# A change to a kernel

A Trainium2 kernel in raw Bass. Each change is traced through the code before it is run; then its result is given, and at the end why.

## The inputs

From the reference program:

~~~python
D_MODEL = 1024
BATCH = 1
SEQ = 256
DEPTH = 1
DEC_BATCH = 8
DEC_SEQ = 4
PAST_LEN = 1024
PAGE_SIZE = 128
MIX_W = D_MODEL
POOL_W = MIX_W // 2
POOL_WINDOWS = (2, 4, 8, 16)
N_POOL_GROUPS = 4
POOL_GW = POOL_W // N_POOL_GROUPS
POOL_STATE = 15
ATT_W = MIX_W - POOL_W
HEAD_DIM = 128
N_HEADS = ATT_W // HEAD_DIM
IDX_HEADS = 8
IDX_DIM = 64
TOPK_MAX = 256
ROPE_THETA = 10000.0
Q_BLOCK = 128
N_KEYS = 128
N_EXPERTS = N_KEYS * N_KEYS
PEER_HEADS = 8
PEER_TOPK = 16
PEER_QDIM = 256
PEER_HALF = PEER_QDIM // 2
PEER_BLOCK = 128
EPS = 1e-6
SPLIT_SIZES = (POOL_W, N_HEADS * HEAD_DIM, HEAD_DIM, HEAD_DIM, IDX_HEADS * IDX_DIM, IDX_DIM, IDX_HEADS)
IN_W = POOL_W + N_HEADS * HEAD_DIM + 2 * HEAD_DIM + IDX_HEADS * IDX_DIM + IDX_DIM + IDX_HEADS
kernel_name = "hybrid_pool_dsa_peer_step"
_drawn_inputs = setup_inputs
def setup_inputs(seed: int = 0) -> dict:
    key = jax.random.key(seed)
    ks = jax.random.split(key, 24)
    f32 = jnp.float32
    n_pages = PAST_LEN // PAGE_SIZE
    n_used = DEC_BATCH * n_pages
    n_pool = (n_used * 5 + 3) // 4
    nrm = lambda k, shape, s: jax.random.normal(k, shape, f32) * s
    perm = jax.random.permutation(ks[0], n_pool)[:n_used]
    return {
        "x_prompt": nrm(ks[1], (BATCH, SEQ, D_MODEL), 1.0),
        "x_sample": nrm(ks[2], (DEC_BATCH, DEC_SEQ, D_MODEL), 1.0),
        "cache_k": nrm(ks[3], (DEPTH, n_pool, PAGE_SIZE, HEAD_DIM), 1.0),
        "cache_v": nrm(ks[4], (DEPTH, n_pool, PAGE_SIZE, HEAD_DIM), 1.0),
        "cache_ik": nrm(ks[5], (DEPTH, n_pool, PAGE_SIZE, IDX_DIM), 1.0),
        "state_pool": nrm(ks[6], (DEPTH, DEC_BATCH, POOL_STATE, POOL_W), 1.0),
        "page_table": perm.reshape(DEC_BATCH, n_pages).astype(jnp.int32),
        "norm1_g": 1.0 + nrm(ks[7], (DEPTH, D_MODEL), 0.02),
        "w_in": nrm(ks[8], (DEPTH, D_MODEL, IN_W), D_MODEL ** -0.5),
        "q_norm_g": 1.0 + nrm(ks[9], (DEPTH, HEAD_DIM), 0.02),
        "k_norm_g": 1.0 + nrm(ks[10], (DEPTH, HEAD_DIM), 0.02),
        "w_pool": nrm(ks[11], (DEPTH, N_POOL_GROUPS, POOL_GW, POOL_GW), POOL_GW ** -0.5),
        "pool_scale": 1.0 + nrm(ks[12], (DEPTH, POOL_W), 0.1),
        "w_o": nrm(ks[13], (DEPTH, MIX_W, D_MODEL), MIX_W ** -0.5),
        "norm2_g": 1.0 + nrm(ks[14], (DEPTH, D_MODEL), 0.02),
        "w_pq": nrm(ks[15], (DEPTH, D_MODEL, PEER_HEADS * PEER_QDIM), D_MODEL ** -0.5),
        "sub_keys": nrm(ks[16], (DEPTH, PEER_HEADS, 2, N_KEYS, PEER_HALF), PEER_HALF ** -0.5),
        "expert_u": nrm(ks[17], (DEPTH, N_EXPERTS, D_MODEL), D_MODEL ** -0.5),
        "expert_v": nrm(ks[18], (DEPTH, N_EXPERTS, D_MODEL), 0.35),
    }
def setup_inputs(seed=0):
    import zlib
    import numpy as np
    out = dict(_drawn_inputs(seed))
    spreads = {}
    factors = {'q_norm_g': 5.968, 'norm2_g': 2.8}
    for name, (base, spread) in spreads.items():
        noise = np.random.default_rng([zlib.crc32(name.encode()), seed]).standard_normal(out[name].shape)
        drawn = base * np.exp(spread * noise) if base else spread * noise
        out[name] = __import__('jax').numpy.asarray(drawn.astype(out[name].dtype))
    for name, factor in factors.items():
        out[name] = (out[name] * factor).astype(out[name].dtype)
    return out
~~~

## The kernel

This version passes the check below. Parts that the changes do not touch are left out, as marked.

~~~python
from contextlib import ExitStack
import numpy as np
import concourse.bass as bass
from concourse import mybir
ALU = mybir.AluOpType
ACT = mybir.ActivationFunctionType
AX = mybir.AxisListType.X
F32 = mybir.dt.float32
F32R = mybir.dt.float32r
BF16 = mybir.dt.bfloat16
I32 = mybir.dt.int32
U32 = mybir.dt.uint32
P = 128
BANK = 512
# ... lines 15 to 19 left out
def shape_constants(SEQ, DB, DS, PAST, NH, HD, IH, ID, NST):
    NT = SEQ + DB * DS
# ... lines 22 to 48 left out
    fold = np.zeros((DB * DS, DB // 4, P), np.float32)
    own = np.zeros((P, DB // 4, DB), np.float32)
    for g in range(DB // 4):
        for j in range(4):
            for h in range(IH):
                for s in range(DS):
                    row = 32 * j + h * DS + s
                    fold[(4 * g + j) * DS + s, g, row] = 1.0
                    own[row, g, 4 * g + j] = 1.0
    iota = np.tile(np.arange(P, dtype=np.float32)[None], (P, 1))
    return dict(c_rope=rope, c_band=band, c_band_state=band_state, c_band_new=band_new, c_causal=causal,
                c_causal_new=causal_new, c_fold=fold, c_own=own, c_ident=np.eye(P, dtype=np.float32), c_iota=iota)
class Named(dict):
    def __init__(self, nc, ctx):
        self.nc, self.ctx = nc, ctx
    def __missing__(self, name):
        self[name] = self.ctx.enter_context(self.nc.semaphore(name))
        return self[name]
# ... lines 67 to 73 stand in the diff
    DS = k_sample.shape[2]
    D = x_t.shape[0] * x_t.shape[1]
    HD, PAGE = cache_kt.shape[2:]
    ID = cache_ikt.shape[2]
# ... lines 78 to 81 left out
    NH = (D - PW) // HD
    NK = keys_t.shape[2]
# ... lines 84 to 88 left out
    KC = D // P
    NS = DB * DS
    NT = SEQ + NS
# ... lines 92 to 106 left out
    psum = ctx.enter_context(nc.psum_tensor("psum", [P, 8, BANK], F32))
    base = (nc.sbuf_base + 63) // 64 * 64
    WORDS = (nc.sbuf_usable_end // 4) - base // 4 - 8
    high = [0]
    def at(name, off, shape, dt=F32):
        n = int(np.prod(shape[1:])) * (2 if dt == BF16 else 4)
        assert off * 4 + n <= WORDS * 4, (name, off, n, WORDS)
        high[0] = max(high[0], off * 4 + n)
        return nc.alloc_sbuf_tensor_at(name, shape, dt, offset=base + off * 4)
    cur = [0]
# ... lines 117 to 121 left out
    ident = take("ident", [P, P])
    iota16 = take("iota16", [P, P], BF16)
    gains = take("gains", [P, 2 * KC + NG])
    NU = NK
# ... lines 126 to 130 left out
    F0 = cur[0]
# ... lines 132 to 139 left out
    cur[0] = W0
# ... lines 141 to 143 left out
    band_state = take("band_state", [DB * NST, NG, NS])
    band_new = take("band_new", [NS, NG, NS])
# ... lines 146 to 153 left out
    diag0 = take("diag0", [P, IH, P])
    assert cur[0] <= W0 + DB * NPG * HD <= W0 + 3 * KC * ZQ
    cur[0] = W0 + DB * NPG * HD
    SLICES = 4
# ... lines 158 to 163 stand in the diff
    prob_p = take("prob_p", [P, NH, SEQ])
    sr_s = at("sr_s", cur[0], [P, 4, NK])
    probT = take("probT", [P, NPG, P])
# ... lines 167 to 169 left out
    cur[0] = Z0
# ... lines 171 to 173 left out
    iqT = at("iqT", A1, [P, IH // 2, SEQ])
    ikT_p = at("ikT_p", A1 + IH // 2 * SEQ, [P, SEQ])
    sq2 = at("sq2", A1, [P, KC, NT])
    h2 = take("h2", [P, KC, NT])
    xT = take("xT", [P, KC, NT])
    D0 = cur[0]
    dT = take("dT", [P, NG, NT])
    assert cur[0] <= F0 + NK * NT
    cur[0] = F0 + NK * NT
# ... lines 183 to 193 left out
    cur[0] = F0 + NK * NT + 8 * D
# ... lines 195 to 206 left out
    cur[0] = F0 + NK * NT + 10 * D
# ... lines 208 to 214 left out
    cur[0] = F0 + NK * NT + 10 * D + 2 * KC * NT
# ... lines 216 to 222 left out
    cur[0] = T0
# ... lines 224 to 228 left out
    cur[0] = Z0 + 2 * RSLOTS * NK
# ... lines 230 to 233 left out
    cur[0] = D0
# ... lines 235 to 237 left out
    assert cur[0] <= F0 + NK * NT
    cur[0] = F0
    RING = 4
    store = take("store", [P, NU, NT])
    w_raw = at("w_raw", cur[0], [P, RING, KC, P])
# ... lines 243 to 255 stand in the diff
    sum_ps = psum[:, 0, 3 * P + 3 * RH:3 * P + 6 * RH].rearrange("p (t h) -> p t h", t=3)
# ... lines 257 to 263 stand in the diff
    def bc(ap, axis, n):
        a = ap.unsqueeze(axis)
# ... lines 266 to 272 stand in the diff
    K_POOL = DB * NPG - K_SP
    UNITS = ((0, 2), (0, 3), (0, 1), (1, 2), (1, 3), (1, 1), (0, 0), (1, 0))
    CHUNKS = (0, 2, 4, 6, 1, 3, 5, 7)
# ... lines 276 to 280 left out
    G_STEPS = NT // NB
    G_END = G_AT + G_STEPS
    LAST = 2 * NU
    assert G_AT % RING == 0 and G_END % RING == 0 and G_END <= NU - RING
    v_rows = expert_v.rearrange("a (n p) d -> (a n) p d", p=P)
    gain_loads = [(pages[0:1, :], page_table.rearrange("b n -> (b n)").unsqueeze(0)), (gains[:, :], gain_cols)]
    early_loads = [
        (rope[0:NS, 2, :], c_rope[SEQ:NT, :]), (rope[:, 0:2, :], c_rope[0:SEQ, :].rearrange("(t p) c -> p t c", p=P)),
# ... lines 289 to 298 left out
    def page_loads(eng, first, cache, dst, width, sem, pages_n):
        with eng.Fori(0, pages_n // 4) as i:
            pg = [eng.value_load(pages[0:1, bass.ds(4 * i + (first + u), 1)], min_val=0, max_val=NPOOL - 1)
                  for u in range(4)]
            for u in range(4):
                eng.dma_start(dst[:, bass.ds((4 * i + (first + u)) * width, width)],
                              cache[0, bass.ds(pg[u], 1), :, :].rearrange("a p d -> (a p) d")).then_inc(sem, 16)
    def ik_loads(eng, first, n, sem="ik_in"):
        page_loads(eng, first, cache_ikt, ikT[:].rearrange("p b k -> p (b k)"), PAGE, S[sem], n)
# ... lines 308 to 314 left out
    with nc.Block() as block:
        @block.sync
        def _(sp):
            for k in range(0, KC, 2):
                sp.dma_start(xT[:, k:k + 2, :], x_t[:, k:k + 2, :]).then_inc(S[f"x_in{k // 2}"], 16)
            sp.dma_start(ident[:], c_ident).then_inc(S["ident_in"], 16)
# ... lines 321 to 326 left out
            sp.dma_start(pool_sample[0, :, 0:NST - DS, :], state_pool[0, :, DS:NST, :]).then_inc(S["out_done"], 16)
# ... lines 328 to 371 left out
            sp.dma_start(pool_prompt[0, 0], z[P - NST:P, 1, 0:PW]).then_inc(S["rows_out"], 16)
# ... lines 373 to 384 left out
            def load_u(row, slot):
                sp.dma_start(w_raw[:, slot], expert_ut[bass.ds(row, 1)].rearrange("a p c j -> p (a c) j")
                             ).then_inc(w_in_ring[slot], 16)
            def load_v(row, slot):
                sp.dma_start(w_raw[:, slot].rearrange("p c j -> p (c j)"),
                             v_rows[bass.ds(row, 1)].rearrange("a p d -> (a p) d")).then_inc(w_in_ring[slot], 16)
# ... lines 391 to 395 left out
            for n in range(FRONT):
                sp.wait_ge(S["prod_done"], n + 1)
                load_u(n + RING, n % RING)
                if n % 3 == 1 and n < 9:
# ... lines 400 to 407 stand in the diff
                    load_u(RING * m + s, s)
            with sp.Fori(0, NU // RING) as m:
                for s in range(RING):
# ... lines 411 to 420 stand in the diff
                n = in_.shape[0]
                return pe.transpose(out, in_, ident[0:n, 0:n])
            pe.wait_ge(S["ones_set"], 1)
# ... lines 424 to 433 left out
            def z_prompt(i, first=0, last=KC):
                if i >= 4 and first == 0:
                    pe.wait_ge(S["zp_copied"], i - 3)
                for k in range(first, last):
# ... lines 438 to 440 left out
            for k in range(KC):
                pe.wait_ge(S["hT_ready"], k + 1)
                pe.wait_ge(S[f"w_in_in{k}"], 32)
                for j in range(4):
                    mm = pe.matmul(psum[32 * j:32 * j + 32, 0, 0:ZQ], hT[:, k, SEQ:NT],
                                   w_cols(j, k), start=(k == 0), stop=(k == KC - 1),
                                   tile_position=(0, 32 * j), skip_group_check=True)
# ... lines 448 to 453 left out
            def scores_s(g, q, keys, new, banks):
                for lo, w, bank in ((0, BANK, banks[0]), (BANK, BANK, banks[1]), (PAST, DS, banks[2])):
                    for j in range(4):
                        k = new(4 * g + j) if lo == PAST else keys(4 * g + j)[:, lo:lo + w]
                        mm = pe.matmul(psum[32 * j:32 * j + 32, bank, 0:w],
                                       q[:, 4 * g + j].rearrange("p h s -> p (h s)"), k, start=True, stop=True,
                                       skip_group_check=True, tile_position=(0, 32 * j))
# ... lines 461 to 472 left out
            tr(psum[:, 3, c0 + NH * n:c0 + (NH + 1) * n], z[0:n, 2, O_K:O_K + HD]).then_inc(S["heads_s_psum"], 1)
# ... lines 474 to 512 left out
            def prompt_idx(t):
# ... lines 514 to 516 left out
                for h in range(IH // 2):
                    for half in range(2):
                        rows = slice(ID * half, ID * (half + 1))
# ... lines 520 to 552 left out
            for g in range(NG):
# ... lines 554 to 557 left out
                pe.matmul(psum[:, bank, 0:REACH], z[:, 0, cols], band0[:, g, :], start=True, stop=False,
                          skip_group_check=True)
                pe.matmul(psum[:, bank, P:SEQ], z[:, 1, cols], band1[:, g, :], start=False, stop=True,
                          skip_group_check=True)
# ... lines 562 to 582 left out
            def wo_first(q):
                slice_in(q)
                for a in range(2):
                    c = CHUNKS[2 * q + a]
                    for k in range(4):
                        mm = pe.matmul(wo_bank(c), w_slice[:, q].rearrange("p (a k) j -> p a k j", a=2)[:, a, k, :],
                                       catT[:, k, 0:SEQ], start=(k == 0 and c % 2 == 0), stop=False,
                                       skip_group_check=True)
# ... lines 591 to 659 left out
            def sample_probs(g):
                pe.wait_ge(S["pnew_ready"], g + 1)
# ... lines 662 to 665 left out
                tr(psum[0:NS, 6 + g, P:2 * P], pnew[:, g, :]).then_inc(S["sT_psum"], 1)
            def sample_values(g):
                pe.wait_ge(S["v_in"], 16 * DB * NPG)
                pe.wait_ge(S["sT_copied"], g + 1)
                for n in range(-1, NPG):
                    for j in range(4):
                        rows = slice(32 * j, 32 * j + 32)
                        a, b = ((pnewT[:, g, rows], z[0:NS, 2, O_V:O_V + HD]) if n < 0 else
                                ((probT_s, probT)[g][:, n, rows], v_cache[:, 4 * g + j, n, :]))
                        mm = pe.matmul(psum[rows, 6 + g, 0:HD], a, b, start=(n < 0), stop=(n == NPG - 1),
                                       tile_position=(0, 32 * j), skip_group_check=True)
                mm.then_inc(S["ys_psum"], 1)
            def sample_heads():
                for g in range(2):
                    pe.wait_ge(S["ys_rows_copied"], g + 1)
                    tr(psum[:, 2 + g, 0:P], ys_rows[:, g, :]).then_inc(S["ysT_psum"], 1)
            def sample_wo():
                pe.wait_ge(S["w_o_in"], 16 * KC)
                pe.wait_ge(S["ys_copied"], 2)
                for k in range(KC):
                    for j in range(4):
                        mm = pe.matmul(psum[32 * j:32 * j + 32, 6, 0:2 * P], catT[:, k, SEQ:NT],
                                       w_o_sb[:, 4 * (k // 4) + j, :, k % 4, :], start=(k == 0), stop=(k == KC - 1),
                                       tile_position=(0, 32 * j), skip_group_check=True)
# ... lines 690 to 730 left out
            def rq_s(i):
# ... lines 732 to 735 left out
                for k in range(KC):
                    for j in range(4):
                        mm = pe.matmul(psum[32 * j:32 * j + 32, 6, 0:P], h2[:, k, SEQ:NT], w_slice[:, j, k, :],
                                       start=(k == 0), stop=(k == KC - 1), tile_position=(0, 32 * j),
                                       skip_group_check=True)
                mm.then_inc(S["rq_s_psum"], 1)
            def rq_s_t(i):
# ... lines 743 to 745 left out
                tr(psum[:, 7, 0:P], q_rows[:, i % 2, :]).then_inc(S["q_tr_psum"], 1)
            def rs_s(i):
                pe.wait_ge(S["q_tr_copied"], i + 1)
                for j in range(4):
                    mm = pe.matmul(psum[32 * i:32 * i + 32, 0, j * NK:(j + 1) * NK],
                                   q_tr[:, i % 2, 32 * j:32 * j + 32], keysT[:, 4 * i + j, :], start=True, stop=True,
                                   skip_group_check=True, tile_position=(0, 32 * i))
                mm.then_inc(S["rs_s_psum"], 1)
            def prod_u(s, n, free=True):
                pe.wait_ge(S["w_hi_ready"], n + 1)
                pe.wait_ge(S["w_lo_ready"], n + 1)
                if free:
                    pe.wait_ge(S["act_free"], n - 3)
                i = 0
                for c in range(KC):
                    for a, b in ((w_hi, h_hi), (w_hi, h_lo), (w_lo, h_hi)):
# ... lines 762 to 764 left out
                mm.then_inc(S["prod_done"], 1)
            def spread(s, k, free=True):
                pe.wait_ge(S["hot_ready"], k + 1)
                if free:
                    pe.wait_ge(S["g_done"], k - 1)
                for b in range(NB):
# ... lines 771 to 776 stand in the diff
                if n == 2:
                    pe.wait_ge(S["rs_copied"], 4)
                prod_u(n % RING, n, n >= RING)
                if n < 12 and n % 3 == 1:
                    rq_s(n // 3)
                if n < 12 and n % 3 == 2:
# ... lines 783 to 791 stand in the diff
                for a in range(3):
                    mm = tr(psum[0:m, SLOT_BANKS[t], a * P:(a + 1) * P],
                            slots[:, t, a].rearrange("p h k -> p (h k)")[:, 0:m])
                mm.then_inc(S["slots_psum"], 1)
            with pe.Fori(SLOTS_AT // RING, G_AT // RING) as m:
# ... lines 797 to 802 left out
            with pe.Fori(G_AT // RING + 1, G_END // RING) as m:
                for s in range(RING):
                    prod_u(s, RING * m + s)
                    spread(s, RING * m + (s - G_AT))
            with pe.Fori(G_END // RING, NU // RING) as m:
                for s in range(RING):
                    prod_u(s, RING * m + s)
            def prod_v(s, v, first=False, last=False):
                pe.wait_ge(S["w_hi_ready"], v + (NU + 1))
# ... lines 812 to 826 stand in the diff
                    mm.then_inc(S["prod_done"], 1)
            for s in range(RING):
                prod_v(s, s, first=(s == 0))
            with pe.Fori(1, NU // RING - 1) as m:
                for s in range(RING):
                    prod_v(s, RING * m + s)
            for s in range(RING):
                prod_v(s, NU - RING + s, last=(s == RING - 1))
        @block.scalar
        def _(act):
            def copy(out, in_):
                return act.activation(out, in_, ACT.Copy)
            for c in range(KC):
                act.wait_ge(S[f"x_in{c // 2}"], 16)
                act.activation(sq[:, c, :], xT[:, c, :], ACT.Square).then_inc(S["sq_ready"], 1)
# ... lines 842 to 849 left out
            def copy_z(i):
                t, j = UNITS[i]
                act.wait_ge(S["zp_done"], i + 1)
                copy(z[:, t, ZQ * j:ZQ * (j + 1)], psum[:, 4 + (i + 1) % 4, 0:ZQ]).then_inc(S["zp_copied"], 1)
# ... lines 854 to 857 left out
            def copy_heads(t):
# ... lines 859 to 864 left out
                copy(qkT[:, 0:NH, cols], psum[:, 0, :].rearrange("p (h t) -> p h t", h=NH)).then_inc(S["heads_copied"], 1)
# ... lines 866 to 880 left out
            copy(w_fold[:].rearrange("p a b -> p (a b)"), psum[:, 2, 0:2 * NS]).then_inc(S["w_fold_copied"], 1)
# ... lines 882 to 887 left out
            copy(score_s[:, PAST:KEYS], psum[0:NS, 2, 0:DS]).then_inc(S["score_s_copied"], 1)
# ... lines 889 to 892 left out
            def idx_relu(t):
                act.wait_ge(S["idx_psum"], t + 1)
                out = (rel_p0, rel_p1)[t][:].rearrange("p h k -> p (h k)")
                rows = (psum[:, 5:7, :], psum[:, 0:4, :])[t].rearrange("p a b -> p (a b)")
                act.activation(out, rows, ACT.Relu).then_inc(S["idx_relu"], 1)
# ... lines 898 to 901 left out
            for g in range(NG):
                act.wait_ge(S["pool_d_psum"], g + 1)
                copy(dT[:, g, :], psum[:, 4 + (g + 1) % 4, 0:NT]).then_inc(S["pool_d_copied"], 1)
# ... lines 905 to 936 left out
            for i, c in enumerate(CHUNKS):
                act.wait_ge(S["x1_prompt"], i + 1)
                act.activation(sq2[:, c, 0:SEQ], xT[:, c, 0:SEQ], ACT.Square).then_inc(S["sq2_ready"], 1)
            act.wait_ge(S["rstd2_half"], 1)
            act.activation(rstd_a[:, 0:SEQ], rstd_b[:, 0:SEQ], ACT.Sqrt).then_inc(S["rstd2_root"], 1)
            def copy_log(g):
# ... lines 943 to 945 left out
                copy(log_s[:, g, PAST:KEYS], psum[:, few, 0:DS]).then_inc(S["log_s_copied"], 1)
            def split_w(s, q, n, free=True):
                act.wait_ge(w_in_ring[s], 16 * q)
                if free:
                    act.wait_ge(S["prod_done"], n - 3)
                copy(w_hi[:, s], w_raw[:, s]).then_inc(S["w_hi_ready"], 1)
            def copy_q(r):
# ... lines 953 to 955 left out
                copy(q_ring[:, r % 2, :], psum[:, r % 2, 0:SEQ]).then_inc(S["rq_copied"], 1)
# ... lines 957 to 960 left out
            def copy_sT(g):
# ... lines 962 to 964 left out
                copy(pnewT[:, g, :], psum[0:NS, 6 + g, P:2 * P]).then_inc(S["sT_copied"], 1)
# ... lines 966 to 970 left out
            copy(h_hi[:, :, 0:SEQ], h2[:, :, 0:SEQ]).then_inc(S["h_hi_p"], 1)
# ... lines 972 to 988 left out
            for g in range(2):
                act.wait_ge(S["ys_psum"], g + 1)
                copy(ys_rows[:, g, :], psum[:, 6 + g, 0:HD]).then_inc(S["ys_rows_copied"], 1)
# ... lines 992 to 999 left out
            copy(wo_rows[:].rearrange("p a b -> p (a b)"), psum[:, 6, 0:2 * P]).then_inc(S["wo_rows_copied"], 1)
            act.wait_ge(S["x1_ready"], 1)
            act.activation(sq2[:, :, SEQ:NT], xT[:, :, SEQ:NT], ACT.Square).then_inc(S["sq2_s_ready"], 1)
# ... lines 1003 to 1007 left out
            copy(h_hi[:, :, SEQ:NT], h2[:, :, SEQ:NT]).then_inc(S["h_hi_s"], 1)
# ... lines 1009 to 1014 left out
            def ahead(m, s, free=True):
                n = RING * m + s
                act.wait_ge(S["prod_done"], n + 1)
                act.activation(store[:, bass.ds(n, 1)].rearrange("p a t -> p (a t)"), psum[:, 2 + s, 0:NT], ACT.Gelu
                               ).then_inc(S["act_free"], 1)
                next_w(s, m, n, free)
            def gated(m, s, done=NT):
                n = RING * m + s
                act.wait_ge(S["prod_done"], n + 1)
                a = act.activation(psum[:, 2 + s, 0:done], psum[:, 2 + s, 0:done], ACT.Gelu)
                if done < NT:
                    a = act.activation(store[:, n, done:NT], psum[:, 2 + s, done:NT], ACT.Gelu)
                a.then_inc(S["act_ready"], 1)
                next_w(s, m, n)
            for n in range(FRONT):
                ahead(n // RING, n % RING, n > 0)
                if n < 12 and n % 3 == 1:
# ... lines 1032 to 1035 left out
                    copy(q_rows[:, i % 2, :], psum[:, 6, 0:P]).then_inc(S["rq_s_copied"], 1)
                if n < 12 and n % 3 == 2:
                    i = n // 3
                    act.wait_ge(S["q_tr_psum"], i + 1)
# ... lines 1040 to 1045 stand in the diff
            with act.Fori(FRONT // RING, EXP_AT // RING) as m:
                for s in range(RING):
                    ahead(m, s)
            act.wait_ge(S["rexp_in"], 3)
# ... lines 1050 to 1054 left out
            with act.Fori(EXP_AT // RING, SLOTS_AT // RING) as m:
                for s in range(RING):
                    ahead(m, s)
            for t in range(3):
                act.wait_ge(S["slots_psum"], t + 1)
                if t < 2:
                    for i, dst in enumerate((iT, jT, wT)):
                        a = copy(dst[:, t * P:(t + 1) * P], psum[:, SLOT_BANKS[t], i * P:(i + 1) * P])
                else:
                    for j in range(4):
                        for i, dst in enumerate((iT, jT, wT)):
                            a = copy(dst[32 * j:32 * j + 32, SEQ:NT],
                                     psum[0:32, SLOT_BANKS[t], i * P + 32 * j:i * P + 32 * j + 32])
                a.then_inc(S["slots_copied"], 1)
            with act.Fori(SLOTS_AT // RING, G_AT // RING) as m:
                for s in range(RING):
                    ahead(m, s)
            for k in range(G_STEPS):
                gated((G_AT + k) // RING, k % RING, weighed(k))
            with act.Fori(G_END // RING, NU // RING - 1) as m:
                for s in range(RING):
                    gated(m, s)
# ... lines 1077 to 1083 stand in the diff
                if s >= 2:
                    act.wait_ge(S["g_done"], G_STEPS)
                    high_ag(s - 2, s - 2, False)
            act.wait_ge(S["act_free"], NU)
            for s in range(RING):
                high_ag((s + 2) % RING, s + 2, s >= 2)
                next_w(s, NU // RING, NU + s)
            with act.Fori(1, NU // RING - 1) as m:
                for s in range(RING):
                    high_ag((s + 2) % RING, RING * m + (s + 2))
                    next_w(s, m + NU // RING, RING * m + (NU + s))
            m = NU // RING - 1
            for s in range(RING):
                if s < 2:
                    high_ag((s + 2) % RING, RING * m + s + 2)
                if s < 1:
                    next_w(s, m + NU // RING, RING * m + NU + s)
        @block.gpsimd
        def _(pool):
# ... lines 1103 to 1115 left out
            for i, t in enumerate(ORDER):
# ... lines 1117 to 1135 left out
                if i == 0:
                    pool.wait_ge(S["idx_rope_done"], 1)
                    for g in range(2):
                        pool.tensor_tensor(fold_iw[:, g, :].rearrange("t (j h s) -> t j h s", j=4, s=DS),
                                           fold[:, g, :].rearrange("t (j h s) -> t j h s", j=4, s=DS),
                                           iw[0:NS, 2, :].unsqueeze(1).unsqueeze(3).to_broadcast([NS, 4, IH, DS]),
                                           ALU.mult).then_inc(S["fold_iw_ready"], 1)
            def k_loads(first, n):
                page_loads(pool, first, cache_kt, kT[:].rearrange("p b k -> p (b k)"), PAGE, S["k_in_pool"], n)
# ... lines 1145 to 1147 left out
            pool.tensor_tensor(diag0[:], bc(ident[:], 1, IH), bc(iw[:, 0, :], 2, P), ALU.mult
                               ).then_inc(S["diag_ready"], 1)
            pool.tensor_tensor(diag1[:], bc(ident[:], 1, IH), bc(iw[:, 1, :], 2, P), ALU.mult
# ... lines 1151 to 1153 left out
            def v_loads(first, n):
                page_loads(pool, first, cache_v, v_cache[:].rearrange("p b n d -> p (b n d)"), HD, S["v_in"], n)
            pool.wait_ge(S["pool_y_psum"], NG)
            v_loads(0, V_FIRST)
# ... lines 1158 to 1163 stand in the diff
                pool.wait_ge(S["w_hi_ready"], n + 1)
                pool.tensor_tensor(w_lo[:, s], w_raw[:, s], w_hi[:, s].bitcast(F32), ALU.subtract
                                   ).then_inc(S["w_lo_ready"], 1)
            low_w(0, 0)
            pool.wait_ge(S["h_hi_s"], 1)
            pool.tensor_tensor(h_lo[:, :, SEQ:NT], h2[:, :, SEQ:NT], h_hi[:, :, SEQ:NT].bitcast(F32), ALU.subtract
                               ).then_inc(S["h_lo_s"], 1)
            low_w(1, 1)
            low_w(2, 2)
            low_w(3, 3)
            with pool.Fori(1, LAST // RING) as m:
                for s in range(RING):
                    low_w(s, RING * m + s)
        @block.vector
        def _(dve):
            steps = [0]
            def settle(ins):
                steps[0] += 1
                ins.then_inc(S["dve_step"], 1)
                dve.wait_ge(S["dve_step"], steps[0])
            def inverse_mean(out, in_, n, half):
                settle(dve.tensor_scalar(out, in_, 1.0 / n, EPS, ALU.mult, ALU.add))
                dve.reciprocal(out, out).then_inc(half, 1)
            dve.wait_ge(S["ssq_done"], 1)
            inverse_mean(rstd_b[:, :], psum[:, 4, 0:NT], D, S["rstd_half"])
# ... lines 1189 to 1192 left out
            for c in range(KC):
                dve.scalar_tensor_tensor(hT[:, c, :], xT[:, c, :], gains[:, c:c + 1], rstd_a[:, :], ALU.mult,
                                         ALU.mult).then_inc(S["hT_ready"], 1)
            def rope_qk(i):
# ... lines 1197 to 1218 left out
                dve.tensor_tensor(x[:, :, 1], tmp[2], tmp[3], ALU.add).then_inc(S["rope_done"], 1)
# ... lines 1220 to 1231 left out
            def max_p(t):
                dve.wait_ge(S["log_p_psum"], t + 1)
                rows = (psum[:, 2, :].rearrange("p (h k) -> p h k", h=NH) if t == 0 else
# ... lines 1235 to 1260 left out
            def add_wo(i):
                c = CHUNKS[i]
                dve.wait_ge(S["wo_psum"], i + 1)
                dve.tensor_tensor(xT[:, c, 0:SEQ], xT[:, c, 0:SEQ], psum[:, 4 + c // 2, (c % 2) * SEQ:(c % 2 + 1) * SEQ],
                                  ALU.add).then_inc(S["x1_prompt"], 1)
# ... lines 1266 to 1286 left out
            dve.scalar_tensor_tensor(bias_s[:, PAST:KEYS], work_s[:, PAST:KEYS], NEG, causal_new[:, :], ALU.mult,
                                     ALU.add).then_inc(S["bias_s_ready"], 1)
# ... lines 1289 to 1297 left out
            for g in range(2):
# ... lines 1299 to 1301 left out
                dve.tensor_tensor(pnew[:, g, :].rearrange("p (b s) -> p b s", b=DB), bc(own[:, g, :], 2, DS),
                                  bc(log_s[:, g, PAST:KEYS], 1, DB), ALU.mult).then_inc(S["pnew_ready"], 1)
# ... lines 1304 to 1388 left out
            def hots(k):
                token = slice(NB * k, NB * (k + 1))
# ... lines 1391 to 1394 left out
                dve.tensor_tensor(eq_ps, bc(iota_ps, 1, NB), bc(iT[:, token], 2, NU), ALU.is_equal
# ... lines 1396 to 1398 left out
                dve.tensor_tensor(i_hot[:, k % 2], eq_ps, bc(wT[:, token], 2, NU), ALU.mult
                                  ).then_inc(S["hot_ready"], 1)
            def gate(s, n, steps, done=NT):
                dve.wait_ge(S["act_ready"], n - (G_AT - 1))
                dve.wait_ge(S["g_done"], steps)
                row = store[:, bass.ds(n, 1)].rearrange("p a t -> p (a t)")[:, 0:done]
                dve.tensor_tensor(row, psum[:, 2 + s, 0:done], row, ALU.mult).then_inc(S["act_free"], 1)
            def weigh(k):
                n = G_AT + k
# ... lines 1408 to 1414 stand in the diff
                dve.tensor_tensor(part[:, 0:n], g[:, 0:n], part[:, 0:n], ALU.mult).then_inc(S["g_done"], 1)
            hots(0)
            for k in range(G_STEPS):
                n = G_AT + k
                if k + 1 < G_STEPS:
# ... lines 1420 to 1423 left out
            gate(RING - 1, G_END - 1, G_STEPS)
            with dve.Fori(G_END // RING, NU // RING - 1) as m:
                for s in range(RING):
                    gate(s, RING * m + s, G_STEPS)
            def low_ag(s, v, free=True):
# ... lines 1429 to 1437 stand in the diff
                    low_ag(s - 2, s - 2, False)
            for s in range(2, RING):
                low_ag(s, s)
# ... lines 1441 to 1451 stand in the diff
    import concourse.bacc as bacc
    from concourse.bass_utils import run_bass_kernel_spmd
    nc = bacc.Bacc("TRN2", target_bir_lowering=False, num_devices=1)
    a = {n: np.ascontiguousarray(inputs[n]) for n in _INS}
    SEQ, D = inputs["x_prompt"].shape[1:]
    DB, DS, _ = inputs["x_sample"].shape
    _, _, PAGE, HD = inputs["cache_k"].shape
    ID = inputs["cache_ik"].shape[3]
    NST, PW = a["state_pool"].shape[2:]
    NH = (D - PW) // HD
    IH = (inputs["w_in"].shape[2] - PW - NH * HD - 2 * HD - ID) // (ID + 1)
    PAST = a["page_table"].shape[1] * PAGE
    KC = D // P
    def cols(w):
        return np.ascontiguousarray(w.reshape(KC, P, -1, P).transpose(2, 1, 0, 3))
    def per_part(g):
        return g.reshape(-1, P).T
    x = np.concatenate([inputs["x_prompt"].reshape(SEQ, D), inputs["x_sample"].reshape(DB * DS, D)])
    a["x_t"] = np.ascontiguousarray(x.reshape(SEQ + DB * DS, KC, P).transpose(2, 1, 0))
    a["cache_kt"] = np.ascontiguousarray(inputs["cache_k"].transpose(0, 1, 3, 2))
    a["cache_ikt"] = np.ascontiguousarray(inputs["cache_ik"].transpose(0, 1, 3, 2))
    a["gain_cols"] = np.ascontiguousarray(np.concatenate(
        [per_part(inputs["norm1_g"]), per_part(inputs["norm2_g"]), per_part(inputs["pool_scale"])], axis=1))
    heads = np.concatenate([np.tile(inputs["q_norm_g"], (NH, 1)), inputs["k_norm_g"]])
    a["head_gains"] = np.ascontiguousarray(np.tile(heads[None], (P, 1, 1)))
    pairs = np.stack([cols(inputs["w_o"][0])[list(pair)] for pair in ((0, 2), (4, 6), (1, 3), (5, 7))])
    a["w_o_half"] = np.ascontiguousarray(np.concatenate(
        [pairs[:, :, :, 4 * h:4 * h + 4].transpose(0, 2, 1, 3, 4) for h in range(2)]).reshape(8, P, KC, P))
    w_in = inputs["w_in"][0]
    a["w_in_blocks"] = np.ascontiguousarray(np.roll(w_in.reshape(KC, P, 4, -1), -1, axis=2))
    a["w_pq_cols"] = cols(inputs["w_pq"][0])
    keys = inputs["sub_keys"][0]
# ... lines 1484 to 1490 stand in the diff
    args = {n: nc.dram_tensor(n, v.shape, mybir.dt.from_np(v.dtype), kind="ExternalInput").ap() for n, v in a.items()}
    for n, shape in outs:
# ... lines 1493 to 1497 stand in the diff
~~~

## The check

Each version is built for the chip and then run in the instruction-level simulator with its race detector on. The run must end, and the outputs must be finite and agree with the reference within bounds. A version can fail by a data race, a semaphore race, a deadlock, NaN or inf, wrong values, a read of memory that it has not written, or a refusal by the build. The simulator fills memory that was never written with NaN and refuses most reads of bytes that still belong to an earlier tile. The race detector takes semaphore waits and drains, with what follows from them, as order. Queue order serves between TensorE's matmuls and transposes, except in the row-tile case below; on another engine it does not order a compute instruction's write after an earlier compute instruction's read, whatever the distance. It also counts as data races, when nothing orders them, two engines on one PSUM bank and 32-partition quadrant, reads included; two matmuls from different row tiles of one tiling mode into one bank and quadrant; and two Pool instructions in which different Q7 cores both read or both write the same 16 partitions, the cores being counted from each operand's start partition. A wait on an engine's compute instruction covers its earlier compute instructions. Most reads of SBUF or PSUM bytes last written under another tensor's name are refused, padding included.

## Change 1, to the kernel above

~~~diff
--- before.py
+++ after.py
@@ -67,7 +67,7 @@
 def hybrid_kernel(nc, x_t, cache_kt, cache_v, cache_ikt, state_pool, page_table, gain_cols, head_gains,
                   w_in_blocks, w_pool, w_o_half, w_pq_cols, keys_t, expert_ut, expert_v, c_rope, c_band, c_band_state, c_band_new, c_causal, c_causal_new,
                   c_fold, c_own, c_ident, c_iota,
-                  y_t, k_prompt, v_prompt, ik_prompt, pool_prompt,
+                  y_rows, y_rows_s, k_prompt, v_prompt, ik_prompt, pool_prompt,
                   k_sample, v_sample, ik_sample, pool_sample):
     DB, NPG = page_table.shape
     SEQ = k_prompt.shape[2]
@@ -158,6 +158,8 @@
     EARLY = 1
     assert cur[0] + (EARLY + 1) * KC * P <= W0 + 3 * KC * ZQ
     diag1 = at("diag1", cur[0] + EARLY * KC * P, [P, IH, P])
+    x_rows = at("x_rows", cur[0], [P, 2, D])
+    x_rows_s = at("x_rows_s", cur[0] + 2 * D, [P, 2 * P])
     w_slice = take("w_slice", [P, SLICES, KC, P])
     rwork = at("rwork", cur[0], [P, 2, 4, NK])
     probT_s = at("probT_s", cur[0], [P, NPG, P])
@@ -243,13 +245,16 @@
     w_lo = take("w_lo", [P, RING, KC, P], F32R)
     w_hi = take("w_hi", [P, RING, KC, P], F32R)
     NB = 4
-    ag_hi = at("ag_hi", cur[0], [P, RING, NT], F32R)
-    ag_lo = at("ag_lo", cur[0] + RING * NT, [P, 2, NT], F32R)
+    ag_hi = at("ag_hi", cur[0], [P, RING, SEQ], F32R)
+    ag_lo = at("ag_lo", cur[0] + RING * SEQ, [P, 2, SEQ], F32R)
+    ag_s = at("ag_s", cur[0] + (RING + 2) * SEQ, [P, 2, NS])
     j_hot = take("j_hot", [P, 2, NB, P])
     i_hot = take("i_hot", [P, 2, NB, NU])
-    x_res = at("x_res", cur[0], [P, KC, NT])
+    x_res = at("x_res", cur[0], [P, 2, D])
+    x_res_s = at("x_res_s", cur[0] + 2 * D, [P, 2 * P])
     h_hi = take("h_hi", [P, KC, NT], F32R)
     h_lo = take("h_lo", [P, KC, NT], F32R)
+    print("WORDS",WORDS,"high",high[0]/4,"F0",F0,"end",cur[0])
     iota_ps = psum[:, 0, 0:P]
     fab_ps = psum[:, 0, P:P + 2 * RH * TK].rearrange("p (c n) -> p c n", c=2)
     top_ps = psum[:, 0, 3 * P:3 * P + 3 * RH].rearrange("p (t h) -> p t h", t=3)
@@ -257,7 +262,8 @@
     sib_ps = psum[:, 1, 0:RSLOTS * TK].rearrange("p (r a) -> p r a", a=TK)
     fab_int = psum[:, 1, RSLOTS * TK:RSLOTS * TK + 2 * RH * TK].bitcast(U32).rearrange("p (c n) -> p c n", c=2)
     eq_ps = psum[:, 1, :].rearrange("p (b i) -> p b i", b=NB)
-    x1_save = nc.dram_tensor("x1_save", [P, KC, NT], F32, kind="Internal").ap()
+    x1_save = nc.dram_tensor("x1_save", [P, 2, D], F32, kind="Internal").ap()
+    x1_save_s = nc.dram_tensor("x1_save_s", [P, 2 * P], F32, kind="Internal").ap()
     S = Named(nc, ctx)
     w_slice_in = [ctx.enter_context(nc.semaphore(f"w_slice_in{i}")) for i in range(SLICES)]
     w_in_ring = [ctx.enter_context(nc.semaphore(f"w_in_ring{i}")) for i in range(RING)]
@@ -266,7 +272,9 @@
         shape = list(a.shape)
         shape[axis] = n
         return a.to_broadcast(shape)
-    FRONT = 16
+    FRONT = 24
+    X_ROWS_AT = (13, 15, 17, 19, 21)
+    Y_ORDER = ((0, 0), (0, 1), (1, 0), (1, 1))
     SPAN = (P, SEQ)
     W_IK = (24, 24, 16)
     K_SP = 44
@@ -400,8 +408,10 @@
                     q = Q_SAMPLE + SLICES * (n // 3 + 1)
                     for i in range(SLICES):
                         load_slice(q + i)
-                if n == 11:
-                    sp.dma_start(x1_save, xT[:]).then_inc(S["x1_saved"], 16)
+                if n == FRONT - 1:
+                    sp.wait_ge(S["x_rows_copied"], len(X_ROWS_AT))
+                    sp.dma_start(x1_save, x_rows[:]).then_inc(S["x1_saved"], 16)
+                    sp.dma_start(x1_save_s, x_rows_s[:]).then_inc(S["x1_saved"], 16)
             with sp.Fori(FRONT // RING + 1, NU // RING) as m:
                 for s in range(RING):
                     sp.wait_ge(S["prod_done"], RING * m + (s - RING + 1))
@@ -411,10 +421,14 @@
                     sp.wait_ge(S["prod_done"], RING * m + (NU + s - RING + 1))
                     load_v(RING * m + s, s)
             sp.dma_start(x_res[:], x1_save).then_inc(S["x_res_in"], 16)
-            for c in range(0, KC, 2):
-                sp.wait_ge(S["y_added"], c + 2)
-                sp.dma_start(y_t[:, c:c + 2, :], x_res[:, c:c + 2, :]).then_inc(S["out_done"], 16)
-            sp.wait_ge(S["out_done"], 16 * (1 + KC // 2))
+            sp.dma_start(x_res_s[:], x1_save_s).then_inc(S["x_res_in"], 16)
+            sp.wait_ge(S["y_added"], 1)
+            sp.dma_start(y_rows_s, x_res_s[:]).then_inc(S["out_done"], 16)
+            for i, (t, h) in enumerate(Y_ORDER):
+                sp.wait_ge(S["y_added"], i + 2)
+                sp.dma_start(y_rows[:, t, BANK * h:BANK * (h + 1)], x_res[:, t, BANK * h:BANK * (h + 1)]
+                             ).then_inc(S["out_done"], 16)
+            sp.wait_ge(S["out_done"], 16 * (2 + len(Y_ORDER)))
         @block.tensor
         def _(pe):
             def tr(out, in_):
@@ -771,6 +785,18 @@
                     mm = pe.matmul(psum[:, 6 + s % 2, b * NU:(b + 1) * NU], j_hot[:, s % 2, b, :],
                                    i_hot[:, s % 2, b, :], start=True, stop=True, skip_group_check=True)
                 mm.then_inc(S["g_psum"], 1)
+            def x1_rows(i):
+                if i >= 2:
+                    pe.wait_ge(S["x_rows_copied"], i - 1)
+                for q in range(4):
+                    if i < 4:
+                        mm = tr(psum[:, 6 + i % 2, q * P:(q + 1) * P], xT[:, 4 * (i % 2) + q, (i // 2) * P:(i // 2 + 1) * P])
+                        continue
+                    for a in range(2):
+                        mm = pe.matmul(psum[32 * q:32 * q + 32, 6, a * P:(a + 1) * P], xT[:, 2 * q + a, SEQ:NT],
+                                       ident[:, :], start=True, stop=True, tile_position=(0, 32 * q),
+                                       skip_group_check=True)
+                mm.then_inc(S["x_rows_psum"], 1)
             pe.wait_ge(S["h_lo_p"], 1)
             pe.wait_ge(S["h_lo_s"], 1)
             for n in range(FRONT):
@@ -783,9 +809,12 @@
                     rq_s_t(n // 3)
                 if 3 <= n < 13 and n % 3 == 0:
                     rs_s(n // 3 - 1)
+                if n in X_ROWS_AT:
+                    x1_rows(X_ROWS_AT.index(n))
             with pe.Fori(FRONT // RING, SLOTS_AT // RING) as m:
                 for s in range(RING):
                     prod_u(s, RING * m + s)
+            pe.wait_ge(S["x_rows_copied"], len(X_ROWS_AT))
             for t in range(3):
                 pe.wait_ge(S["slots_ready"], t + 1)
                 m = P if t < 2 else 2 * TK
@@ -812,15 +841,22 @@
                 pe.wait_ge(S["w_lo_ready"], v + (NU + 1))
                 pe.wait_ge(S["ag_hi_ready"], v + 1)
                 pe.wait_ge(S["ag_lo_ready"], v + 1)
-                for c in range(KC):
-                    if first and c == 0:
-                        pe.wait_ge(S["g_done"], G_STEPS)
-                    if first and c >= 4:
-                        pe.wait_ge(S["act_free"], NU + (c - 7))
-                    i = 0
-                    for a, b in ((w_hi, ag_hi[:, s, :]), (w_hi, ag_lo[:, s % 2, :]), (w_lo, ag_hi[:, s, :])):
-                        mm = pe.matmul(psum[:, (c + 6) % 8, 0:NT], a[:, s, c, :], b, start=(first and i == 0), stop=(last and i == 2), skip_group_check=True)
-                        i += 1
+                if first:
+                    pe.wait_ge(S["g_done"], G_STEPS)
+                    pe.wait_ge(S["act_free"], NU - 3)
+                for j in range(4):
+                    mm = pe.matmul(psum[32 * j:32 * j + 32, 2, 0:2 * P], ag_s[:, s % 2, :],
+                                   w_raw[:, s, 2 * j:2 * j + 2, :].rearrange("p c d -> p (c d)"), start=first,
+                                   stop=last, tile_position=(0, 32 * j), skip_group_check=True)
+                if last:
+                    mm.then_inc(S["y_psum"], 1)
+                for i, (t, h) in enumerate(Y_ORDER):
+                    tokens = slice(t * P, (t + 1) * P)
+                    parts = ((ag_hi[:, s, tokens], w_hi), (ag_hi[:, s, tokens], w_lo), (ag_lo[:, s % 2, tokens], w_hi))
+                    for k, (a, b) in enumerate(parts):
+                        mm = pe.matmul(psum[:, (i + 6) % 8, :], a,
+                                       b[:, s, 4 * h:4 * h + 4, :].rearrange("p c d -> p (c d)"),
+                                       start=(first and k == 0), stop=(last and k == 2), skip_group_check=True)
                     if last:
                         mm.then_inc(S["y_psum"], 1)
                 if not last:
@@ -1040,6 +1076,14 @@
                     if i >= 2:
                         act.wait_ge(S["rs_s_psum"], i - 1)
                     copy(q_tr[:, i % 2, :], psum[:, 7, 0:P]).then_inc(S["q_tr_copied"], 1)
+                if n in X_ROWS_AT:
+                    i = X_ROWS_AT.index(n)
+                    act.wait_ge(S["x_rows_psum"], i + 1)
+                    if i < 4:
+                        a = copy(x_rows[:, i // 2, BANK * (i % 2):BANK * (i % 2 + 1)], psum[:, 6 + i % 2, :])
+                    else:
+                        a = copy(x_rows_s[:, :], psum[:, 6, 0:2 * P])
+                    a.then_inc(S["x_rows_copied"], 1)
                 if n == 13:
                     act.wait_ge(S["rs_s_psum"], 4)
                     copy(sr_s[:].rearrange("p a b -> p (a b)"), psum[:, 0, :]).then_inc(S["sr_s_copied"], 1)
@@ -1077,7 +1121,7 @@
             def high_ag(s, v, free=True):
                 if free:
                     act.wait_ge(S["prod_done"], v + (NU - 3))
-                copy(ag_hi[:, s, :], store[:, bass.ds(v, 1)].rearrange("p a t -> p (a t)")
+                copy(ag_hi[:, s, :], store[:, bass.ds(v, 1)].rearrange("p a t -> p (a t)")[:, 0:SEQ]
                      ).then_inc(S["ag_hi_ready"], 1)
             for s in range(RING):
                 gated(NU // RING - 1, s)
@@ -1158,6 +1202,7 @@
             pool.wait_ge(S["log_p_psum"], 2)
             v_loads(V_FIRST, DB * NPG - V_FIRST)
             pool.wait_ge(S["h_hi_p"], 1)
+            pool.wait_ge(S["pnew_ready"], 2)
             pool.tensor_tensor(h_lo[:, :, 0:SEQ], h2[:, :, 0:SEQ], h_hi[:, :, 0:SEQ].bitcast(F32), ALU.subtract
                                ).then_inc(S["h_lo_p"], 1)
             def low_w(s, n):
@@ -1408,7 +1453,7 @@
                 dve.wait_ge(S["g_psum"], k + 1)
                 if k == 0:
                     dve.wait_ge(S["act_free"], n)
-                    dve.wait_ge(S["x1_saved"], 16)
+                    dve.wait_ge(S["x1_saved"], 32)
                 g = psum[:, 6 + k % 2, :].rearrange("p (b i) -> p i b", i=NU)
                 part = store[:, :, NB * k:NB * (k + 1)]
                 dve.tensor_copy(part[:, n:NU], g[:, n:NU])
@@ -1429,9 +1474,10 @@
                 dve.wait_ge(S["ag_hi_ready"], v + 1)
                 if free:
                     dve.wait_ge(S["prod_done"], v + (NU - 1))
-                dve.tensor_tensor(ag_lo[:, s % 2, :],
-                                  store[:, bass.ds(v, 1)].rearrange("p a t -> p (a t)"),
-                                  ag_hi[:, s, :].bitcast(F32), ALU.subtract).then_inc(S["ag_lo_ready"], 1)
+                row = store[:, bass.ds(v, 1)].rearrange("p a t -> p (a t)")
+                dve.tensor_copy(ag_s[:, s % 2, :], row[:, SEQ:NT])
+                dve.tensor_tensor(ag_lo[:, s % 2, :], row[:, 0:SEQ], ag_hi[:, s, :].bitcast(F32), ALU.subtract
+                                  ).then_inc(S["ag_lo_ready"], 1)
             for s in range(RING):
                 gate(s, NU - RING + s, G_STEPS)
                 if s >= 2:
@@ -1441,11 +1487,13 @@
             with dve.Fori(1, NU // RING) as m:
                 for s in range(RING):
                     low_ag(s, RING * m + s)
-            dve.wait_ge(S["x_res_in"], 16)
-            for c in range(KC):
-                dve.wait_ge(S["y_psum"], c + 1)
-                dve.tensor_tensor(x_res[:, c, :], x_res[:, c, :], psum[:, (c + 6) % 8, 0:NT], ALU.add
-                                  ).then_inc(S["y_added"], 1)
+            dve.wait_ge(S["x_res_in"], 32)
+            dve.wait_ge(S["y_psum"], 1)
+            dve.tensor_tensor(x_res_s[:, :], x_res_s[:, :], psum[:, 2, 0:2 * P], ALU.add).then_inc(S["y_added"], 1)
+            for i, (t, h) in enumerate(Y_ORDER):
+                dve.wait_ge(S["y_psum"], i + 2)
+                rows = x_res[:, t, BANK * h:BANK * (h + 1)]
+                dve.tensor_tensor(rows, rows, psum[:, (i + 6) % 8, :], ALU.add).then_inc(S["y_added"], 1)
     ctx.close()
 _INS = ["cache_v", "state_pool", "page_table", "w_pool", "expert_v"]
 def kernel(**inputs):
@@ -1484,7 +1532,7 @@
     a["keys_t"] = np.ascontiguousarray(keys.reshape(-1, keys.shape[2], HD).transpose(2, 0, 1))
     a["expert_ut"] = np.ascontiguousarray(inputs["expert_u"].reshape(-1, P, KC, P).transpose(0, 3, 2, 1))
     a.update(shape_constants(SEQ, DB, DS, PAST, (D - PW) // HD, HD, IH, ID, NST))
-    outs = [("y_t", (P, D // P, SEQ + DB * DS)),
+    outs = [("y_rows", (P, 2, D)), ("y_rows_s", (P, 2 * P)),
             ("k_prompt", (1, 1, SEQ, HD)), ("v_prompt", (1, 1, SEQ, HD)), ("ik_prompt", (1, 1, SEQ, ID)),
             ("pool_prompt", (1, 1, NST, PW)), ("k_sample", (1, DB, DS, HD)), ("v_sample", (1, DB, DS, HD)),
             ("ik_sample", (1, DB, DS, ID)), ("pool_sample", (1, DB, NST, PW))]
@@ -1493,5 +1541,6 @@
         args[n] = nc.dram_tensor(n, shape, F32, kind="ExternalOutput").ap()
     hybrid_kernel(nc, **args)
     r = run_bass_kernel_spmd(nc, [a], core_ids=[0])
-    y = np.ascontiguousarray(r.results[0]["y_t"].transpose(2, 1, 0)).reshape(SEQ + DB * DS, D)
-    return (y[:SEQ].reshape(1, SEQ, D), y[SEQ:].reshape(DB, DS, D)) + tuple(r.results[0][n] for n, _ in outs[1:])
+    y = np.ascontiguousarray(r.results[0]["y_rows"].transpose(1, 0, 2)).reshape(1, SEQ, D)
+    y_s = np.ascontiguousarray(r.results[0]["y_rows_s"].reshape(4, DB * DS, 2 * P).transpose(1, 0, 2))
+    return (y, y_s.reshape(DB, DS, D)) + tuple(r.results[0][n] for n, _ in outs[2:])
~~~

### Trace

1. The hunks in order.
 - Signature: `y_t` becomes `y_rows, y_rows_s`.
 - SBUF: `x_rows` (2048 words) and `x_rows_s` (256) are laid at the start of `w_slice`.
 - `ag_hi` and `ag_lo` shrink to SEQ columns, `ag_s` [P, 2, NS] is new, and `x_res` is split into `x_res` and `x_res_s`. A print is added.
 - `x1_save` is reshaped and `x1_save_s` added in DRAM.
 - `FRONT` goes 16 to 24; `X_ROWS_AT` and `Y_ORDER` are new.
 - SP: the save moves to n = 23 with two DMAs; the tail reloads and stores five pieces.
 - PE: `x1_rows` (banks 6, 7), a wait on `x_rows_copied`, and `prod_v` rewritten (bank 2 for sample rows, banks 6, 7, 0, 1 for prompt rows, `w_raw` as an operand).
 - ACT: copies into `x_rows`; `high_ag` cut to SEQ.
 - Pool: a wait on `pnew_ready`.
 - DVE: `x1_saved` to 32, `ag_s` copied, final adds reshaped.
 - Host: output shapes and reassembly.

2. `x1_rows` in the banks. At n = 13, i = 0 uses bank 6; i = 1 at n = 15 uses bank 7; i = 2 waits `x_rows_copied` 1, i = 3 waits 2, and i = 4 waits 3. Bank 6 is reused by i = 2 after copy 0 and by i = 4 after copy 2, so each reuse is guarded. Earlier, bank 7 held the `rq_s_t` transpose, and `rs_s(3)` at n = 12 waits `q_tr_copied` 4 before n = 15. Bank 6 held `rq_s(3)` at n = 10; the wait inside `rq_s_t` on its copy is in lines left out, but ACT's `q_rows` copy precedes its `q_tr` copy in ACT's order, and a wait on the latter covers it.

3. Does `x_rows` overwrite live weights? `rq_s(3)` at n = 10 is the last reader of `w_slice`. ACT writes `x_rows` only after `x_rows_psum` 1, a later PE instruction, and a wait on it covers the n = 10 matmuls. Clear on that side. Whether the save at n = 23 can meet store rows written by `ahead` depends on W0 against F0, which is in a left-out line; no wait on `x1_saved` is printed before `weigh(0)`. That stays open.

4. Save and reload counts. Two DMAs add 16 each to `x1_saved`, and DVE waits 32, the full count. The reload adds 32 to `x_res_in`, and DVE waits 32. `x_res` plus `x_res_s` is 2048 + 256 = 2304 words, equal to KC*NT = 8*288, so it stays over `h_hi`, whose last reader is a `prod_u` covered by the final `prod_done` waits. `out_done`: one early, one for the sample, four in `Y_ORDER`, 6*16 as waited. These agree.

5. `FRONT` = 24. SP at n = 23 waits for 5 copies; PE issues the fifth group at n = 21, and ACT copies it at n = 21. `prod_u(n)` needs `act_free` n - 3 only, so n = 14 needs 11 while ACT handles n = 13. No cycle. `EXP_AT` and `SLOTS_AT` are in left-out lines.

6. The `ag_*` buffers. `j_hot` takes words 0..1023 and `i_hot` 1024..2047 from that offset. `ag_hi` now ends at 1024, `ag_lo` covers 1024..1535, and `ag_s` 1536..1599. ACT waits `g_done` G_STEPS before the first `high_ag`, and DVE's `low_ag` waits `ag_hi_ready`, so PE's hot reads are over. `ag_s[:, s % 2]` is rewritten for v after `prod_done` v + NU - 1, hence product v - 2 is done. `ag_lo_ready` comes from the later DVE instruction and covers the copy.

7. PSUM in `prod_v`. Bank 2 last held u-product NU - 4, and its gate is within `act_free` NU - 3. Four j tiles write four different quadrants of bank 2, so each `start=first` clears only its own quadrant; the Trainium skill's page on PSUM puts the zero region at bank times written quadrants. The prompt outputs are 128 by 512, one bank each, and `g_done` frees banks 6, 7, 0 and 1. Operand dtypes pair up: F32 with F32 for the sample, F32R with F32R for the prompt.

8. New operand `w_raw[:, s, 2 * j:2 * j + 2, :]` in `prod_v`: who last wrote those bytes? The allocation is `w_raw = at("w_raw", cur[0], [P, RING, KC, P])`, line 242. `at` does not advance `cur`. The next line, 243, is the first context line of the second allocation hunk: `w_lo = take("w_lo", [P, RING, KC, P], F32R)`. So is `w_lo` placed at the same `cur[0]`? The offsets written elsewhere settle it: with `store` ending at F0 + NK*NT, `w_lo` and `w_hi` are 4096 words each, reaching + 8*D, then the hots reach + 10*D, and `h_hi`, `h_lo` reach + 10*D + 2*KC*NT. Those are exactly the three later `cur[0]` values. There is no separate 4096 words for `w_raw`; it shares all its bytes with `w_lo`.

9. Run it at v = 0. SP's `load_v` fills `w_raw[:, 0]`. ACT copies it to `w_hi[:, 0]`. Pool runs `pool.tensor_tensor(w_lo[:, s], w_raw[:, s], w_hi[:, s].bitcast(F32), ALU.subtract` in place: slot 0's bytes become the residual, under the name `w_lo`. PE in `prod_v` waits `w_lo_ready` v + (NU + 1) = NU + 1, so that subtraction has finished. Then the first matmul reads `w_raw[:, 0, 0:2, :]`. Could a reload come between? `load_v(4, 0)` waits `prod_done` NU + 1, which follows this very product. So on every schedule the bytes are last written as `w_lo`.

10. The same happens at every v: v = 4 in slot 0 waits `w_lo_ready` NU + 5, and v = 127 in slot 3 waits 2*NU, always after the in-place subtraction. Had the read been allowed, the sample rows would be the residual product only, losing almost all of the expert contribution.

11. Remaining places. The host reassembly of sample rows, `reshape(4, 32, 256).transpose(1, 0, 2)`, matches quadrant j holding columns 256j..256j+255. Prompt rows match `(P, 2, D)`. Pool's wait on `pnew_ready` 2 sits before h_lo, which PE needs only ahead of its product loop; the printed lines show no cycle.

12. Weighing. Certain on every schedule: the first `prod_v` matmul reads `w_raw` after Pool rewrote those bytes as `w_lo`, which the check refuses. Wrong sample values lie behind it. Only possible: a conflict of `x_rows` with store rows, resting on unseen lines. The forecast is a refused read of another tensor's bytes.

Verdict before the run: it reads memory that it has not written, or goes out of bounds (chance of passing: 4 in 100).

### Result

The version read memory that it had not written, or went out of bounds.

~~~text
RuntimeError: Attempt to read data for sbuf tensor w_raw_139 (id: 96) accessed memory that's potentially conflicting with
  - w_lo_140 (line 115, 
~~~

## Trying a fix

Steps 8 to 10 found this fault: the message refuses a read of `w_raw_139` over bytes of `w_lo_140`, as `prod_v` does through its new `w_raw` operand. The text is cut after line 115, the `at` helper. The repair can supply the whole weight from live names, `w_hi` plus `w_lo`.

~~~diff
--- before.py
+++ after.py
@@ -846,7 +846,9 @@
                     pe.wait_ge(S["act_free"], NU - 3)
                 for j in range(4):
-                    mm = pe.matmul(psum[32 * j:32 * j + 32, 2, 0:2 * P], ag_s[:, s % 2, :],
-                                   w_raw[:, s, 2 * j:2 * j + 2, :].rearrange("p c d -> p (c d)"), start=first,
-                                   stop=last, tile_position=(0, 32 * j), skip_group_check=True)
+                    for k, b in enumerate((w_hi, w_lo)):
+                        mm = pe.matmul(psum[32 * j:32 * j + 32, 2, 0:2 * P], ag_s[:, s % 2, :],
+                                       b[:, s, 2 * j:2 * j + 2, :].rearrange("p c d -> p (c d)").bitcast(F32),
+                                       start=(first and k == 0), stop=(last and k == 1),
+                                       tile_position=(0, 32 * j), skip_group_check=True)
                 if last:
                     mm.then_inc(S["y_psum"], 1)
~~~

Both operands are read under the names that last wrote them, after the waits already in `prod_v`, and their sum restores the weight for the unsplit F32 `ag_s`. Each quadrant is started once and stopped once; no buffer or count changes. The risks are the build's view of an F32 bitcast as a matmul operand, and the open question of step 3, where `ahead` may meet `x_rows` before the save ends. Neither looks likely. Chance of passing: 80 in 100.

The patched version passed the check.

The run confirms that the read of `w_raw` was the one fault the check refused, and that the F32 bitcast builds; the patched version was not run on a chip. The patch cures the fault: the sample rows get both halves of the weight. It gives up the single unsplit operand, with eight sample matmuls per `prod_v` instead of four.

## Why change 1 failed

The rule is the check's refusal of bytes last written under another name, which the message reports.

Before the change, the printed reads of the raw weight were ACT's copy and Pool's subtraction; neither came after Pool's write to the same slot, and `prod_v` took only the two split halves.

A chip would be harmed too, by the code: the matmul would get the residual instead of the weights (not run).

The trace in hindsight. Steps 8 and 9 decided it.

Step 5 is false at "`prod_u(n)` needs `act_free` n - 3 only": `prod_u` also waits `w_hi_ready` n + 1 and `w_lo_ready` n + 1. Nothing in the result turned on it.

Steps 2, 3 and 5 rested partly on left-out lines, and step 8 on `take` advancing `cur`, which its own offset sums support. The patch leaves `x_rows` and the store rows of step 3 as they were, and the check reported no conflict between them; the lines that would show why are left out.

To carry over. When a change adds a later read of a staging buffer that was laid with `at` without advancing the cursor, find what shares its bytes and whether an in-place step has rewritten them by the wait that guards the new read.
